# A change to a kernel

A Trainium2 kernel in Tile. Each change is traced through the code before it is run; then its result is given, and at the end why.

## The inputs

From the reference program:

~~~python
D_MODEL = 2048
BATCH = 1
SEQ = 256
DEPTH = 2
HEAD_DIM = 128
N_HEADS_BRANCH = 4
BRANCH_WIDTH = N_HEADS_BRANCH * HEAD_DIM
N_BRANCHES = 4
MIX_WIDTH = N_BRANCHES * BRANCH_WIDTH
MLA_Q_RANK = 384
MLA_KV_RANK = 256
MLA_NOPE = 128
MLA_ROPE = 64
MLA_V = 128
ROPE_THETA = 10000.0
DILATED_PATTERNS = ((128, 1), (512, 4), (2048, 16))
IDX_HEADS = 16
IDX_DIM = 64
TOPK_MAX = 256
DIFF_QK_DIM = HEAD_DIM // 2
REL_BUCKETS = 32
REL_MAX_DIST = 2048
N_BIAS_HEADS = 3 * N_HEADS_BRANCH
Q_BLOCK = 128
NORM_EPS = 1e-6
NEG_INF = -1e30
IN_SPLITS = (
    ("a_cq", MLA_Q_RANK), ("a_ckv", MLA_KV_RANK), ("a_krope", MLA_ROPE),
    ("b_q", BRANCH_WIDTH), ("b_k", BRANCH_WIDTH), ("b_v", BRANCH_WIDTH),
    ("c_q", BRANCH_WIDTH), ("c_k", BRANCH_WIDTH), ("c_v", BRANCH_WIDTH),
    ("c_qidx", IDX_HEADS * IDX_DIM), ("c_kidx", IDX_DIM), ("c_widx", IDX_HEADS),
    ("d_q", BRANCH_WIDTH), ("d_k", BRANCH_WIDTH), ("d_v", BRANCH_WIDTH),
    ("gate", MIX_WIDTH),
)
def setup_inputs(seed: int = 0) -> dict:
    key = jax.random.key(seed)
    ks = jax.random.split(key, 20)
    f32 = jnp.float32
    def nrm(k, shape, s):
        return jax.random.normal(k, shape, f32) * s
    def gain(k, shape):
        return 1.0 + 0.05 * jax.random.normal(k, shape, f32)
    return {
        "x": nrm(ks[0], (BATCH, SEQ, D_MODEL), 1.0),
        "c": nrm(ks[1], (BATCH, D_MODEL), 1.0),
        "w_ada": nrm(ks[2], (DEPTH, D_MODEL, 3 * D_MODEL), 0.5 * D_MODEL ** -0.5),
        "b_ada": nrm(ks[3], (DEPTH, 3 * D_MODEL), 0.02),
        "g_pre": gain(ks[4], (DEPTH, D_MODEL)),
        "g_post": gain(ks[5], (DEPTH, D_MODEL)),
        "w_in": nrm(ks[6], (DEPTH, D_MODEL, IN_WIDTH), D_MODEL ** -0.5),
        "g_q_a": gain(ks[7], (DEPTH, MLA_Q_RANK)),
        "w_uq_a": nrm(ks[8], (DEPTH, MLA_Q_RANK, N_HEADS_BRANCH * (MLA_NOPE + MLA_ROPE)), MLA_Q_RANK ** -0.5),
        "g_kv_a": gain(ks[9], (DEPTH, MLA_KV_RANK)),
        "w_ukv_a": nrm(ks[10], (DEPTH, MLA_KV_RANK, N_HEADS_BRANCH * (MLA_NOPE + MLA_V)), MLA_KV_RANK ** -0.5),
        "lam_q1": nrm(ks[11], (DEPTH, DIFF_QK_DIM), 0.1),
        "lam_k1": nrm(ks[12], (DEPTH, DIFF_QK_DIM), 0.1),
        "lam_q2": nrm(ks[13], (DEPTH, DIFF_QK_DIM), 0.1),
        "lam_k2": nrm(ks[14], (DEPTH, DIFF_QK_DIM), 0.1),
        "g_sub_d": gain(ks[15], (DEPTH, HEAD_DIM)),
        "w_out": nrm(ks[16], (DEPTH, MIX_WIDTH, D_MODEL), MIX_WIDTH ** -0.5),
        "rel_bias": nrm(ks[17], (REL_BUCKETS, N_BIAS_HEADS), 0.5),
    }
def setup_inputs(seed=0):
    import zlib
    import numpy as np
    out = dict(_drawn_inputs(seed))
    spreads = {}
    factors = {'g_q_a': 8.0,
     'g_kv_a': 6.258,
     'lam_q1': 3.455,
     'lam_k1': 3.439,
     'lam_q2': 4.1,
     'lam_k2': 4.663,
     'g_sub_d': 3.466}
    for name, (base, spread) in spreads.items():
        noise = np.random.default_rng([zlib.crc32(name.encode()), seed]).standard_normal(out[name].shape)
        drawn = base * np.exp(spread * noise) if base else spread * noise
        out[name] = __import__('jax').numpy.asarray(drawn.astype(out[name].dtype))
    for name, factor in factors.items():
        out[name] = (out[name] * factor).astype(out[name].dtype)
    return out
~~~

## The kernel

This version passes the check below.

~~~python
import math
from contextlib import ExitStack
import concourse.bass as bass
import concourse.tile as tile
from concourse import mybir
from concourse._compat import with_exitstack
F32 = mybir.dt.float32
F32R = mybir.dt.float32r
AF = mybir.ActivationFunctionType
ALU = mybir.AluOpType
AX = mybir.AxisListType
P = 128
D = 2048
S = 256
T = S // P
KT = D // P
KQ = 4
NL = 2
NH = 4
EPS = 1e-6
NEG = -1e30
MARK = -3e38
QR = 384
GW0 = QR + 16
GW1 = 384
(IDX0, IDX1, B_Q, B_K, B_V, C_Q, C_K, C_V, D_Q, D_K, D_V, GATE) = range(12)
LAT_Q, LAT_KV = -2, -1
C_ID, C_COS, C_SIN, C_MASK, C_HOT, C_ADD, C_END = (0, 128, 384, 640, 896, 1280, 1664)
PACE = {"open": 0, "phase1": 1.75, "phase": 1.7, "last": 1.25, "gate0": 0.5, "gate1": 1.75, "gate2": 1.75, "gate3": 1.75, "d": 1.0, "out": 1.0, "next": 1}
UNIT = {"b": 2, "early": 0, "a": 1, "c": 0, "d": 2}
PRIO = {"b": 0, "a": 50, "c": 50, "d": 0}
ORDER = ["X1ca2x03", "Xcax1203"]
LEAD = "bd"
EXTRA = 2
PACK = [0, 1]
PHASES = [[[0], [1], [2, 3], [4, 5], [6, 7]], [[0, 1, 2, 3], [4, 5, 6, 7]]]
UPTO = [[None, None, (0, 3), (0, 5), (0, 7)], [None, (1, 7)]]
HEAD = 4
K2 = KT // 2
NORM_ACT = 1
LATE = 6
OWN3 = 1
UNITS_OF = 12
SM_PAR, SM_LAM, SM_END = 16, 196, 708
N_PAR = 90
@with_exitstack
def trunk(ctx: ExitStack, tc: tile.TileContext, a):
    nc = tc.nc
    pool = lambda name, bufs=1, **kw: ctx.enter_context(tc.tile_pool(name=name, bufs=bufs, **kw))
    const = pool("const")
    big = pool("big")
    hp = pool("hp")
    lay = pool("lay")
    qkv = pool("qkv", 2)
    work = pool("work", 4)
    small = pool("small", 4)
    rawp = pool("rawp", 8)
    splp = pool("splp", 3)
    dram = pool("dram", 1, space=bass.MemoryType.DRAM)
    psm = pool("psm", 4, space=bass.MemoryType.PSUM)
    psa = pool("psa", 3, space=bass.MemoryType.PSUM)
    psd = pool("psd", 1, space=bass.MemoryType.PSUM)
    cst = const.tile([P, C_HOT], F32, name="cst")
    sml = const.tile([P, SM_LAM], F32, name="sml")
    nc.sync.dma_start(sml, a["small"][:, 0:SM_LAM])
    c_sb = sml[:, 0:KT]
    xt = [big.tile([P, 4, S], F32, name=f"big{q}") for q in range(KQ)]
    for q in range(KQ):
        nc.sync.dma_start(xt[q], a["xt"][:, 4 * q:4 * q + 4, :])
    nc.scalar.dma_start(cst[:, 0:P], a["cst"][:, 0:P])
    ident = cst[:, C_ID:C_ID + P]
    mhalf = const.tile([P, 8], F32, name="mhalf")
    nc.vector.memset(mhalf, -0.5)
    ones = const.tile([P, P], F32, name="ones")
    nc.vector.memset(ones, 1.0)
    def rsqrt_mean(out, ssq, n, w):
        ms = small.tile([P, 8], F32, name="ms")
        nc.vector.tensor_scalar(ms[:, :w], ssq, 1.0 / n, EPS, op0=ALU.mult, op1=ALU.add)
        nc.gpsimd.tensor_tensor(out, ms[:, :w], mhalf[:, :w], op=ALU.pow)
    sc = const.tile([P, KT], F32, name="sc")
    crep = lay.tile([P, 12 * S], F32, name="strip")[:, 0:32 * KT].rearrange("p (k r) -> p k r", r=32)
    nc.scalar.activation(sc, c_sb, AF.Tanh, scale=0.5)
    nc.vector.scalar_tensor_tensor(sc, sc, 1.0, c_sb, op0=ALU.add, op1=ALU.mult)
    nc.vector.tensor_scalar(sc, sc, 0.5, None, op0=ALU.mult)
    nc.vector.tensor_copy(crep, sc.unsqueeze(2).to_broadcast([P, KT, 32]))
    scb = const.tile([P, D], F32, name="scb")
    def make_row():
        row = a["c_row"]
        nc.gpsimd.dma_start(scb, bass.AP(tensor=row.tensor, offset=row.offset, ap=[[0, P], [1, D]]))
        for q in range(4):
            v = scb[:, 512 * q:512 * (q + 1)]
            th = work.tile([P, 512], F32, name="wk")
            nc.scalar.activation(th, v, AF.Tanh, scale=0.5)
            nc.vector.scalar_tensor_tensor(v, th, 1.0, v, op0=ALU.add, op1=ALU.mult)
    class Ada:
        def __init__(self):
            self.todo, self.loaded = [], []
            self.ps = self.part = None
            self.due = 0.0
            self.pace = self.unit = 0
            self.behind = None
        def load(self):
            li, u, n = self.todo.pop(0)
            w = rawp.tile([P, 1024], F32, name="raw")
            nc.sync.dma_start(w, a["w_ada"][UNITS_OF * li + u - 2, n])
            self.loaded.append((li, u, n, w))
        def sum(self):
            while self.loaded:
                li, u, n, w = self.loaded.pop(0)
                if n == 0:
                    self.part = small.tile([P, 8], F32, name="part")
                with tc.issue_after(self.behind):
                    nc.vector.scalar_tensor_tensor(w, w, 0.5, scb[:, 1024 * (n % 2):1024 * (n % 2 + 1)],
                                                   op0=ALU.mult, op1=ALU.mult, accum_out=self.part[:, n:n + 1])
                if n == 7:
                    self.finish(layers[li], li, u)
        def columns(self, lhs, w, last, n):
            for q in range(4):
                nc.tensor.matmul(self.ps[32 * q:32 * q + 32, 0:n], lhs, w[:, n * q:n * (q + 1)],
                                 start=not self.started, stop=last, tile_position=(0, 32 * q))
            self.started = True
        def opening(self, L, k2):
            for c in range(K2):
                yield
                if c == 0:
                    self.ps, self.started = psd.tile([P, 512], F32, name="ada_ps"), False
                w = rawp.tile([P, 1024], F32, name="raw")
                nc.sync.dma_start(w, a["w_ada0"][k2, c])
                for j in range(2):
                    self.columns(crep[:, 2 * c + j, :], w[:, 512 * j:512 * (j + 1)], 2 * c + j == KT - 1, 128)
            sb = work.tile([P, 512], F32, name="wk")
            nc.vector.transpose(sb[:, 0:128], self.ps[:, 0:128])
            v = sb[:, 0:128].rearrange("p (k r) -> p k r", r=32)[:, :, 0]
            self.modulation(L, k2, v[:, 0:2], v[:, 2:4])
            yield
        def modulation(self, L, k2, shift, scale):
            if k2 == 0:
                L.shift = lay.tile([P, KT], F32, name="shift", bufs=2)
                L.gain = lay.tile([P, KT], F32, name="gain", bufs=2)
            ks = slice(2 * k2, 2 * k2 + 2)
            nc.vector.tensor_add(L.shift[:, ks], shift, L.par[:, 2 * k2:2 * k2 + 2])
            g = L.gain[:, ks]
            nc.vector.scalar_tensor_tensor(g, scale, 1.0, L.par[:, 16 + 2 * k2:18 + 2 * k2],
                                           op0=ALU.add, op1=ALU.add)
            nc.vector.tensor_mul(g, g, L.par[:, 32 + 2 * k2:34 + 2 * k2])
        def finish(self, L, li, u):
            v = small.tile([P, 4], F32, name="parts")
            nc.vector.tensor_add(v, self.part[:, 0:8:2], self.part[:, 1:8:2])
            if u < K2:
                self.modulation(L, u, v[:, 0:2], v[:, 2:4])
            else:
                h, j = (u - K2) // 2, (u - K2) % 2
                if j == 0:
                    self.gate = small.tile([P, 8], F32, name="gcol", bufs=2)
                gc = self.gate[:, 4 * j:4 * j + 4]
                c0 = 54 + 4 * (u - K2)
                nc.vector.tensor_add(gc, v, L.par[:, c0:c0 + 4])
                nc.vector.tensor_mul(gc, gc, L.par[:, c0 + 16:c0 + 20])
                if j == 1:
                    L.row[h] = row = dram.tile([8, P], F32, name=f"row{li}{h}")
                    nc.gpsimd.dma_start(bass.AP(tensor=row.tensor, offset=row.offset, ap=[[1, P], [P, 8]]), self.gate)
        def stage(self, name, unit):
            self.pace, self.unit = PACE[name], unit
        def add(self, li, u):
            self.todo += [(li, u, n) for n in range(8)]
        def run(self, pace):
            self.sum()
            self.due += pace
            while self.due >= 1 and self.todo and self.todo[0][:2] <= self.limit:
                self.due -= 1
                self.load()
        def until(self, li, u):
            self.sum()
            while self.todo and self.todo[0][:2] <= (li, u):
                self.load()
                if len(self.loaded) == 2:
                    self.sum()
            self.sum()
            self.due = 0.0
    ada = Ada()
    class Layer:
        def __init__(self):
            self.row = [None, None]
            self.xt = None
            self.mix = [None] * 4
        def mixed(self, g):
            if self.mix[g] is None:
                lead = "abcd".index(self.lead)
                self.mix[g] = big.tile([P, 4, S], F32, name=f"big{3 if g == lead else lead if g == 3 else g}")
            return self.mix[g]
        def cols(self, t, c, w):
            return self.x[t][c // 1024][:, c % 1024:c % 1024 + w]
    layers = [Layer() for _ in range(NL)]
    def load_small(li):
        L = layers[li]
        lam = work.tile([P, 4, 64], F32, name="wk")
        nc.gpsimd.dma_start(lam, a["small"][:, SM_LAM + 256 * li:SM_LAM + 256 * (li + 1)])
        pr = lam[:, 0::2, :]
        nc.vector.tensor_mul(pr, pr, lam[:, 1::2, :])
        sm = small.tile([P, 2], F32, name="lamsm")
        nc.vector.tensor_reduce(sm, pr, axis=AX.X, op=ALU.add)
        nc.scalar.activation(sm, sm, AF.Exp)
        L.lam = lay.tile([P, 1], F32, name="lamv", bufs=2)
        lam_init = 0.8 - 0.6 * math.exp(-0.3 * li)
        nc.vector.scalar_tensor_tensor(L.lam, sm[:, 1:2], lam_init, sm[:, 0:1],
                                       op0=ALU.subtract, op1=ALU.subtract)
        L.gsub = lay.tile([P, 2], F32, name="gsub", bufs=2)
        for j in range(2):
            nc.vector.tensor_scalar(L.gsub[:, j:j + 1], L.par[:, 53:54], (1.0 - lam_init) / (1 + j), None, op0=ALU.mult)
    strip = None
    def make_strip():
        nonlocal strip
        strip = lay.tile([P, 12, S], F32, name="strip")
        hot = work.tile([P, 512], F32, name="wk")[0:32, 0:384]
        nc.gpsimd.dma_start(hot, a["cst"][0:32, C_HOT:C_ADD])
        addm = work.tile([P, 512], F32, name="wk")[0:12, 0:384]
        nc.gpsimd.dma_start(addm, a["cst"][0:12, C_ADD:C_END])
        rb = small.tile([32, 12], F32, name="rb", bufs=1)
        nc.gpsimd.dma_start(rb, a["rel_bias"])
        lp = psa.tile([P, 512], F32, name="att")[0:12, 0:384]
        nc.tensor.matmul(lp, rb, hot, start=True, stop=True)
        line = work.tile([P, 512], F32, name="wk")[0:12, 0:384]
        nc.vector.tensor_add(line, lp, addm)
        ld = dram.tile([12, 384], F32, name="line")
        nc.gpsimd.dma_start(ld, line)
        nc.gpsimd.dma_start(strip, bass.AP(tensor=ld.tensor, offset=ld.offset + 1, ap=[[1, P], [384, 12], [1, S]]))
    def strip_of(h0, nh, t):
        return strip[:, h0:h0 + nh, 0:P * (t + 1)][:, :, ::-1]
    def bank():
        return psm.tile([P, 512], F32, name="main")
    def split(src, w, to=None):
        hi, lo = to or (splp.tile([P, 1024], F32R, name=n)[:, :w] for n in ("whi", "wlo"))
        nc.scalar.copy(hi, src)
        ada.behind = nc.vector.tensor_sub(lo, src, hi).ins
        return hi, lo
    def weights(src, w, k2s, own=()):
        left = len(k2s)
        for k2 in k2s:
            raw = rawp.tile([P, 1024], F32, name="raw")[:, :2 * w]
            nc.sync.dma_start(raw, src[k2 // 2][:, 2 * w * (k2 % 2):2 * w * (k2 % 2 + 1)])
            hi, lo = (v.rearrange("p (a b) -> p a b", a=2) for v in split(raw, 2 * w, own[-left] if left <= len(own) else None))
            left -= 1
            for i in range(2):
                yield 2 * k2 + i, hi, lo, i
            if k2 % 2 or len(k2s) == 1:
                ada.run(ada.pace)
    def mm3(out, sh, sl, mh, ml, first, last):
        kw = dict(skip_group_check=True)
        nc.tensor.matmul(out, sh, mh, start=first, stop=False, **kw)
        nc.tensor.matmul(out, sh, ml, start=False, stop=False, **kw)
        nc.tensor.matmul(out, sl, mh, start=False, stop=last, **kw)
    class Act:
        def __init__(self):
            self.h = [hp.tile([P, 4, S], F32R, name=f"act_hi{q}") for q in range(KQ)]
            self.l = [hp.tile([P, 4, S], F32R, name=f"act_lo{q}") for q in range(KQ)]
        def at(self, kt, ts=slice(0, S)):
            return self.h[kt // 4][:, kt % 4, ts], self.l[kt // 4][:, kt % 4, ts]
    def tok_major(act, src, w, k2s, extra=0, ps=None, span=None, late=0, own=()):
        if ps is None:
            ps = [bank(), bank()]
        k0, k1 = span or (2 * k2s[0], 2 * k2s[-1] + 1)
        def tokens(t, kt, wh, wl, i):
            ah, al = act.at(kt, slice(t * P, (t + 1) * P))
            mm3(ps[t][:, 0:w], ah, al, wh[:, i, 0:w], wl[:, i, 0:w], kt == k0, kt == k1)
        held = []
        for n, (kt, wh, wl, i) in enumerate(weights(src, w + extra, k2s, own)):
            if n >= KT - late:
                held.append((kt, wh, wl, i))
                tokens(0, *held[-1])
                continue
            for t in range(T):
                tokens(t, kt, wh, wl, i)
            if extra:
                mm3(ps[0][0:extra, 256:512], wh[:, i, w:w + extra], wl[:, i, w:w + extra],
                    *act.at(kt), False, kt == k1)
        for x in held:
            tokens(1, *x)
        return ps
    def feat_major(act, src, k2s):
        ps = [bank(), bank()]
        k0, k1 = 2 * k2s[0], 2 * k2s[-1] + 1
        for kt, wh, wl, i in weights(src, 512, k2s):
            for m in range(4):
                ms = slice(m * P, (m + 1) * P)
                mm3(ps[m // 2][:, m % 2 * S:(m % 2 + 1) * S], wh[:, i, ms], wl[:, i, ms], *act.at(kt), kt == k0 and m % 2 == 0, kt == k1)
        return ps
    def latent(L, g, k2s, **kw):
        if g == LAT_Q:
            return tok_major(L.act, a["w_g0"][L.li], GW0, k2s, **kw)
        return tok_major(L.act, a["w_g1"][L.li], 256, k2s, GW1 - 256, **kw)
    def project(L, g, k2s, old=None):
        if g in (LAT_Q, LAT_KV):
            ps = latent(L, g, k2s)
        elif g in (B_V, C_V, D_V):
            ps = tok_major(L.act, a["w_g"][L.li, g], 512, k2s)
        else:
            ps = feat_major(L.act, a["w_g"][L.li, g], k2s)
        put(L, g, ps, k2s[0] > 0, old)
    def put(L, g, ps, add, old=None):
        dst = L.dest[g]
        for t, w in enumerate({LAT_Q: (GW0, GW0), LAT_KV: (512, 256)}.get(g, (512, 512))):
            d = dst[t] if g == LAT_KV else dst[:, t, :]
            if add:
                nc.vector.tensor_add(d, d if old is None else old[:, t, :], ps[t][:, :w])
            else:
                nc.scalar.copy(d, ps[t][:, :w])
    def norm_row(L, t):
        ssp = small.tile([P, 4], F32, name="ssp")
        jk = bank()
        for h in range(4):
            nc.scalar.activation(jk, L.cols(t, 512 * h, 512), AF.Square, accum_out=ssp[:, h:h + 1])
        ss = small.tile([P, 1], F32, name="ss")
        nc.vector.tensor_reduce(ss, ssp, axis=AX.X, op=ALU.add)
        rms_row(L, t, ss)
    def norm_rows_of_turned(L):
        acc = work.tile([P, 2, S], F32, name="on", bufs=1)
        for k2 in range(K2):
            sq = work.tile([P, 2, S], F32, name="wk") if k2 else acc
            nc.scalar.activation(sq, L.xt[k2 // 2][:, 2 * (k2 % 2):2 * (k2 % 2) + 2, :], AF.Square)
            if k2:
                nc.vector.tensor_add(acc, acc, sq)
        rs = []
        for t in range(T):
            rs.append(bank()[:, 0:1])
            for j in range(2):
                nc.tensor.matmul(rs[t], acc[:, j, t * P:(t + 1) * P], ones[:, 0:1], start=j == 0, stop=j == 1)
        yield
        for t in range(T):
            rms_row(L, t, rs[t])
        yield
    def rms_row(L, t, ss):
        rstd = small.tile([P, 1], F32, name="rstd")
        rsqrt_mean(rstd, ss, D, 1)
        if t == 0:
            L.rrow = lay.tile([P, S], F32, name="rrow")
        dg = work.tile([P, 512], F32, name="wk")[:, 0:P]
        nc.vector.tensor_scalar(dg, ident, rstd, None, op0=ALU.mult)
        rp = bank()[:, 0:P]
        nc.tensor.matmul(rp, ones, dg, start=True, stop=True)
        nc.scalar.copy(L.rrow[:, t * P:(t + 1) * P], rp)
    def turned(L, k2):
        tp = psa.tile([P, 2, S], F32, name="att")
        for t in range(T):
            for j in range(2):
                kt = 2 * k2 + j
                nc.tensor.transpose(tp[:, j, t * P:(t + 1) * P], L.cols(t, kt * P, P), ident)
        return tp
    def modulated(L, k2):
        if L.xt is not None:
            tp = L.xt[k2 // 2][:, 2 * (k2 % 2):2 * (k2 % 2) + 2, :]
        else:
            tp = L.tp.pop(0) if L.tp else turned(L, k2)
        full = work.tile([P, 2, S], F32, name="wk")
        for j in range(2):
            kt = 2 * k2 + j
            f, shift = full[:, j, :], L.shift[:, kt:kt + 1]
            hi, lo = L.act.at(kt)
            nc.vector.scalar_tensor_tensor(f, tp[:, j, :], L.gain[:, kt:kt + 1], L.rrow,
                                           op0=ALU.mult, op1=ALU.mult)
            nc.scalar.activation(hi, f, AF.Identity, bias=shift)
            done = nc.vector.scalar_tensor_tensor(lo, f, shift, hi, op0=ALU.add, op1=ALU.subtract)
        ada.behind = done.ins
    UNITS = ((0, (0, 1, 2, 3)), (1, (0, 1)), (1, (2, 3)))
    def scaled(out, src, by):
        if NORM_ACT:
            nc.scalar.activation(out, src, AF.Copy, scale=by)
        else:
            nc.vector.tensor_scalar(out, src, by, None, op0=ALU.mult)
    def exps(lg, nh, sw):
        mx = small.tile([P, 4], F32, name="mx", bufs=8)
        sm = small.tile([P, 4], F32, name="sm", bufs=8)
        nc.vector.tensor_reduce(mx[:, :nh], lg, axis=AX.X, op=ALU.max)
        nc.vector.tensor_scalar(mx[:, :nh], mx[:, :nh], -1.0, None, op0=ALU.mult)
        for i in range(nh):
            nc.scalar.activation(lg[:, i, :], lg[:, i, :], AF.Exp, bias=mx[:, i:i + 1],
                                 accum_out=sm[:, i:i + 1])
        return sm
    def transposed(pr):
        tp = psa.tile([P, 512], F32, name="att")
        for b in range(4):
            nc.tensor.transpose(tp[:, b * P:(b + 1) * P], pr[:, b * P:(b + 1) * P], ident)
        pt = work.tile([P, 512], F32, name="pt", bufs=2)
        nc.scalar.copy(pt, tp)
        return pt
    def attention(L, qk, v, scale, bias, base, gated=False):
        units = []
        for (t, heads), lgt in zip(UNITS, L.spare):
            ada.run(ada.unit)
            nh, sw = len(heads), P * (t + 1)
            ps = psa.tile([P, 512], F32, name="att")
            lv = ps.rearrange("p (h s) -> p h s", h=nh)
            qk(lv, t, heads, sw)
            lg = lgt.rearrange("p (h s) -> p h s", h=nh)
            nc.vector.scalar_tensor_tensor(lg, lv, scale, bias(t, heads), op0=ALU.mult, op1=ALU.add)
            units.append((t, heads, nh, sw, lgt, lg))
        for t, heads, nh, sw, lgt, lg in units:
            sm = exps(lg, nh, sw)
            rc = small.tile([P, 4], F32, name="rc")
            nc.vector.reciprocal(rc[:, :nh], sm[:, :nh])
            for i in range(nh):
                scaled(lg[:, i, :], lg[:, i, :], rc[:, i:i + 1])
            pt = transposed(lgt)
            po = psa.tile([P, 512], F32, name="att")
            for i, h in enumerate(heads):
                for st in range(t + 1):
                    b = i * (t + 1) + st
                    nc.tensor.matmul(po[:, i * P:(i + 1) * P], v[:, st, h * P:(h + 1) * P],
                                     pt[:, b * P:(b + 1) * P], start=st == 0, stop=st == t)
            m = L.mixed(base)[:, heads[0]:heads[0] + nh, t * P:(t + 1) * P]
            ov = po[:, 0:nh * P].rearrange("p (h s) -> p h s", h=nh)
            if gated:
                nc.vector.scalar_tensor_tensor(m, ov, 0.5, m, op0=ALU.mult, op1=ALU.mult)
            else:
                nc.scalar.copy(m, ov)
    def strip_bias(h0):
        def bias(t, heads):
            return strip_of(h0 + heads[0], len(heads), t)
        return bias
    def plain_qk(q, k):
        def qk(lv, t, heads, sw):
            for i, h in enumerate(heads):
                nc.tensor.matmul(lv[:, i, :], q[:, h, t * P:(t + 1) * P], k[:, h, 0:sw], start=True, stop=True)
        return qk
    def swapped(dst, src, n):
        for b in range(0, n, 32):
            nc.scalar.copy(dst[b:b + 32], src[b ^ 32:(b ^ 32) + 32])
    def rope(dsts, plain, swap, n):
        tmp = work.tile([P, 512], F32, name="wk")
        nc.vector.tensor_mul(tmp[:n, 0:256], swap, cst[:n, C_SIN:C_SIN + S])
        nc.vector.tensor_mul(tmp[:n, 256:512], plain, cst[:n, C_COS:C_COS + S])
        for dst in dsts:
            nc.vector.tensor_add(dst, tmp[:n, 0:256], tmp[:n, 256:512])
    def latents(L):
        L.lat = (qkv.tile([P, 5, S], F32R, name="lat_hi", bufs=1), qkv.tile([P, 5, S], F32R, name="lat_lo", bufs=1))
        L.kidx = qkv.tile([P, S], F32, name="kidx", bufs=1)
        L.wid = qkv.tile([P, T, 16], F32, name="wid", bufs=1)
        L.kr = qkv.tile([P, 2, S], F32, name="kr", bufs=1)
        nc.gpsimd.memset(L.kr, 0.0)
        lq, lkv = L.dest[LAT_Q], L.dest[LAT_KV]
        nc.vector.tensor_scalar(L.wid, lq[:, :, QR:GW0], 1.0 / 32.0, None, op0=ALU.mult)
        for src, w, k0, g0 in (((lq[:, 0, :], lq[:, 1, :]), QR, 0, 48), (lkv, 256, 3, 51)):
            n = w // P
            ss = small.tile([P, 2], F32, name="ss")
            rstd = small.tile([P, 2], F32, name="rstd")
            for t in range(T):
                jk = work.tile([P, 512], F32, name="wk")
                nc.scalar.activation(jk[:, :w], src[t][:, 0:w], AF.Square, accum_out=ss[:, t:t + 1])
            rsqrt_mean(rstd, ss, w, 2)
            for t in range(T):
                xt = work.tile([P, 512], F32, name="wk")
                nc.vector.tensor_scalar(xt[:, :w], src[t][:, 0:w], rstd[:, t:t + 1], None, op0=ALU.mult)
                tp = psa.tile([P, 512], F32, name="att")
                for j in range(n):
                    nc.tensor.transpose(tp[:, j * P:(j + 1) * P], xt[:, j * P:(j + 1) * P], ident)
                for j in range(n):
                    hi, lo = (v[:, k0 + j, t * P:(t + 1) * P] for v in L.lat)
                    src_j, g = tp[:, j * P:(j + 1) * P], L.par[:, g0 + j:g0 + j + 1]
                    nc.scalar.activation(hi, src_j, AF.Copy, scale=g)
                    nc.vector.scalar_tensor_tensor(lo, src_j, g, hi, op0=ALU.mult, op1=ALU.subtract)
        e0 = lkv[0][:, 256:512]
        for r in range(2):
            nc.vector.tensor_copy(L.kidx[64 * r:64 * r + 64, :], e0[64:P, :])
        if PACK[L.li]:
            kk = big.tile([P, 2, 512], F32R, name="big2")
            L.kparts = kk[:, 0, 0:S], kk[:, 1, 0:S]
            nc.scalar.copy(L.kparts[0], L.kidx)
            nc.vector.tensor_sub(L.kparts[1], L.kidx, L.kparts[0])
        sw = work.tile([P, 512], F32, name="wk")[0:64, 0:256]
        swapped(sw, e0, 64)
        rope((L.kr[0:64, 0, :], L.kr[64:P, 1, :]), e0[0:64, :], sw, 64)
    def branch_a(L, gated):
        (lh, ll), kr = L.lat, L.kr
        qn = qkv.tile([P, 4, S], F32, name="q")
        kn = qkv.tile([P, 4, S], F32, name="k")
        va = qkv.tile([P, T, 512], F32, name="v")
        qr = qkv.tile([P, 2, S], F32, name="qr", bufs=1)
        def up(src, w, n):
            raw = rawp.tile([P, 1024], F32, name="raw")[:, :w]
            nc.sync.dma_start(raw, src)
            return [v.rearrange("p (k c) -> p k c", k=n) for v in split(raw, w)]
        def feat(out, wh, wl, c, k0, n, first):
            for kt in range(n):
                mm3(out, wh[:, kt, c:c + P], wl[:, kt, c:c + P], lh[:, k0 + kt, :], ll[:, k0 + kt, :],
                    first and kt == 0, kt == n - 1)
        wh, wl = up(a["w_uq"][L.li, 0], 768, 3)
        rp = bank().rearrange("p (j s) -> p j s", j=2)
        for j in range(2):
            feat(rp[:, j, :], wh, wl, j * P, 0, 3, j == 0)
        sw = work.tile([P, 2, S], F32, name="wk")
        swapped(sw, rp, P)
        for j in range(2):
            rope((qr[:, j, :],), rp[:, j, :], sw[:, j, :], P)
        for g in range(2):
            qp = bank().rearrange("p (j s) -> p j s", j=2)
            wh, wl = up(a["w_uq"][L.li, 1 + g], 768, 3)
            for i in range(2):
                feat(qp[:, i, :], wh, wl, i * P, 0, 3, i == 0)
            nc.scalar.copy(qn[:, 2 * g:2 * g + 2, :], qp)
        wh, wl = up(a["w_ukv"][L.li, 0], 1024, 2)
        for j in range(2):
            kp = bank().rearrange("p (j s) -> p j s", j=2)
            for i in range(2):
                feat(kp[:, i, :], wh, wl, (2 * j + i) * P, 3, 2, i == 0)
            nc.scalar.copy(kn[:, 2 * j:2 * j + 2, :], kp)
        wh, wl = up(a["w_ukv"][L.li, 1], 1024, 2)
        for t in range(T):
            vp = bank()
            ts = slice(t * P, (t + 1) * P)
            for kt in range(2):
                mm3(vp, lh[:, 3 + kt, ts], ll[:, 3 + kt, ts], wh[:, kt, :], wl[:, kt, :], kt == 0, kt == 1)
            nc.scalar.copy(va[:, t, :], vp)
        def qk(lv, t, heads, sw):
            for i, h in enumerate(heads):
                nc.tensor.matmul(lv[:, i, :], qn[:, h, t * P:(t + 1) * P], kn[:, h, 0:sw], start=True, stop=False)
                nc.tensor.matmul(lv[:, i, :], qr[:, h // 2, t * P:(t + 1) * P], kr[:, h % 2, 0:sw],
                                 start=False, stop=True)
        def bias(t, heads):
            return cst[:, C_MASK + P * (1 - t):C_MASK + S].unsqueeze(1).to_broadcast(
                [P, len(heads), P * (t + 1)])
        attention(L, qk, va, 192.0 ** -0.5, bias, 0, gated)
    def index_scores(L, g):
        qi = L.dest[IDX0 + g].rearrange("p t (a s) -> p (t a) s", a=2)
        sc, kidx, wid = L.sc, L.kidx, L.wid
        if g == 0:
            for t in range(T):
                nc.vector.tensor_copy(sc[t], cst[:, C_MASK + P * (1 - t):C_MASK + S])
        if PACK[L.li]:
            qp = big.tile([P, 2, 4, P], F32R, name="big3")
            for r in range(2):
                own, other = (slice(64 * v, 64 * v + 64) for v in (r, 1 - r))
                nc.scalar.copy(qp[own, r], qi[own, :, P:S])
                nc.vector.tensor_sub(qp[other, r], qi[own, :, P:S], qp[own, r])
        for t in range(T):
            ada.run(ada.unit)
            sw = P * (t + 1)
            for jp in range(2):
                for r in range(2):
                    rs = slice(64 * r, 64 * r + 64)
                    dp = psa.tile([P, 512], F32, name="att")
                    for u in range(2):
                        out = dp[:, u * sw:(u + 1) * sw]
                        if t == 0 or not PACK[L.li]:
                            nc.tensor.matmul(out, qi[rs, 2 * jp + u, t * P:(t + 1) * P], kidx[rs, 0:sw], start=True, stop=True)
                        else:
                            for part in range(2):
                                nc.tensor.matmul(out, qp[:, r, 2 * jp + u, :], L.kparts[part], start=part == 0, stop=part == 1)
                    rl = work.tile([P, 512], F32, name="wk")
                    nc.scalar.activation(rl[:, 0:2 * sw], dp[:, 0:2 * sw], AF.Relu)
                    for u in range(2):
                        h = g * 8 + (2 * jp + u) * 2 + r
                        nc.vector.scalar_tensor_tensor(sc[t], rl[:, u * sw:(u + 1) * sw],
                                                       wid[:, t, h:h + 1], sc[t],
                                                       op0=ALU.mult, op1=ALU.add)
    def index_select(L):
        for t in range(T):
            s = L.sc[t]
            for _ in range(S // 4 // 8):
                m8 = small.tile([P, 8], F32, name="m8")
                nc.vector.max(m8, s)
                nc.vector.match_replace(s, m8, s, MARK)
            nc.vector.tensor_scalar(s, s, -2e38, NEG, op0=ALU.is_gt, op1=ALU.mult)
            for h in range(NH):
                nc.gpsimd.tensor_add(L.cb[t][:, h, :], strip_of(4 + h, 1, t)[:, 0, :], s)
    def branch_d(L, gated):
        q, k, v = heads_of(L, (D_Q, D_K, D_V))
        units = []
        for n, (t, heads) in enumerate(UNITS):
            ada.run(ada.unit)
            nh, sw = len(heads), P * (t + 1)
            lps = [psa.tile([P, 512], F32, name="att").rearrange("p (h s) -> p h s", h=nh) for _ in range(2)]
            for i, h in enumerate(heads):
                for half in range(2):
                    rs = slice(64 * half, 64 * half + 64)
                    nc.tensor.matmul(lps[half][:, i, :], q[rs, h, t * P:(t + 1) * P], k[rs, h, 0:sw],
                                     start=True, stop=True)
            es = L.spare4[2 * n:2 * n + 2]
            lgs = [e.rearrange("p (h s) -> p h s", h=nh) for e in es]
            for half in range(2):
                nc.vector.scalar_tensor_tensor(lgs[half], lps[half], 0.125, strip_bias(8)(t, heads),
                                               op0=ALU.mult, op1=ALU.add)
            units.append((t, heads, nh, sw, es[0], lgs))
        for t in range(T):
            on = work.tile([P, 512], F32, name="on", bufs=1)
            ssq = small.tile([P, 4], F32, name="dss")
            rst = small.tile([P, 4], F32, name="drs")
            r1s = small.tile([P, 4], F32, name="dr1")
            for tt, heads, nh, sw, e, lgs in units:
                if tt != t:
                    continue
                sms = [exps(lg, nh, sw) for lg in lgs]
                hs = slice(heads[0], heads[0] + nh)
                nc.vector.reciprocal(r1s[:, hs], sms[0][:, :nh])
                r2 = small.tile([P, 4], F32, name="rc")
                nc.vector.reciprocal(r2[:, :nh], sms[1][:, :nh])
                cf = small.tile([P, 4], F32, name="cf")
                nc.vector.scalar_tensor_tensor(cf[:, :nh], r2[:, :nh], L.lam[:, 0:1], sms[0][:, :nh],
                                               op0=ALU.mult, op1=ALU.mult)
                for i in range(nh):
                    nc.vector.scalar_tensor_tensor(lgs[0][:, i, :], lgs[1][:, i, :], cf[:, i:i + 1],
                                                   lgs[0][:, i, :], op0=ALU.mult, op1=ALU.add)
                pt = transposed(e)
                po = psa.tile([P, 512], F32, name="att")
                for i, h in enumerate(heads):
                    for st in range(t + 1):
                        b = i * (t + 1) + st
                        nc.tensor.matmul(po[:, i * P:(i + 1) * P], pt[:, b * P:(b + 1) * P],
                                         v[:, st, h * P:(h + 1) * P], start=st == 0, stop=st == t)
                for i, h in enumerate(heads):
                    nc.scalar.activation(on[:, h * P:(h + 1) * P], po[:, i * P:(i + 1) * P], AF.Copy,
                                         scale=r1s[:, h:h + 1])
            jk = work.tile([P, 512], F32, name="wk")
            for h in range(NH):
                nc.scalar.activation(jk[:, h * P:(h + 1) * P], on[:, h * P:(h + 1) * P], AF.Square,
                                     accum_out=ssq[:, h:h + 1])
            rsqrt_mean(rst, ssq, P, 4)
            for h in range(NH):
                nc.vector.tensor_scalar(on[:, h * P:(h + 1) * P], on[:, h * P:(h + 1) * P], rst[:, h:h + 1],
                                        None, op0=ALU.mult)
            tp = psa.tile([P, 512], F32, name="att")
            for h in range(NH):
                nc.tensor.transpose(tp[:, h * P:(h + 1) * P], on[:, h * P:(h + 1) * P], ident)
            m = L.mixed(3)[:, :, t * P:(t + 1) * P]
            tv = tp.rearrange("p (h s) -> p h s", h=NH)
            if gated:
                nc.vector.scalar_tensor_tensor(m, tv, L.gsub[:, 1:2], m, op0=ALU.mult, op1=ALU.mult)
            else:
                nc.scalar.activation(m, tv, AF.Copy, scale=L.gsub[:, 0:1])
    QKV = {"b": (B_Q, B_K, B_V), "c": (C_Q, C_K, C_V), "d": (D_Q, D_K, D_V)}
    def buffers(L):
        acc = lay.tile([P, 2 * GW0 + 768], F32, name="lat_acc")
        idx = lay.tile([P, D], F32, name="idx")
        L.spare = [acc[:, 512 * j:512 * (j + 1)] for j in range(3)]
        L.spare4 = [idx[:, 512 * j:512 * (j + 1)] for j in range(4)] + L.spare[:2]
        idx = idx.rearrange("p (g t c) -> p g t c", g=2, t=2)
        L.dest = {LAT_Q: acc[:, 0:2 * GW0].rearrange("p (t c) -> p t c", t=2),
                  LAT_KV: (acc[:, 2 * GW0:2 * GW0 + 512], acc[:, 2 * GW0 + 512:]),
                  IDX0: idx[:, 0], IDX1: idx[:, 1]}
        cbuf = lay.tile([P, 1920], F32, name="cbuf")
        L.sc = [cbuf[:, 1536:1664], cbuf[:, 1664:1920]]
        L.cb = [cbuf[:, 0:512].rearrange("p (h s) -> p h s", h=NH),
                cbuf[:, 512:1536].rearrange("p (h s) -> p h s", h=NH)]
    def qkv_buffers(L, gs):
        for g, n in zip(gs, "qkv"):
            L.dest[g] = qkv.tile([P, 2, 512], F32, name=n)
    def heads_of(L, gs):
        q, k = (L.dest[g].rearrange("p t (a s) -> p (t a) s", a=2) for g in gs[:2])
        return q, k, L.dest[gs[2]]
    def after(L, g):
        if g == LAT_KV:
            latents(L)
        elif g == IDX0:
            index_scores(L, 0)
        elif g == IDX1:
            index_scores(L, 1)
            index_select(L)
        elif g == (B_V if L.lead == "b" else D_V):
            (branch_b if L.lead == "b" else branch_d)(L, False)
    def branch_b(L, gated):
        q, k, v = heads_of(L, (B_Q, B_K, B_V))
        attention(L, plain_qk(q, k), v, P ** -0.5, strip_bias(0), 1, gated)
    def branch_c(L, gated):
        q, k, v = heads_of(L, (C_Q, C_K, C_V))
        attention(L, plain_qk(q, k), v, P ** -0.5,
                  lambda t, heads: L.cb[t][:, heads[0]:heads[0] + len(heads), :], 2, gated)
    def gate(L, g, first=False):
        gp = feat_major(L.act, a["w_g"][L.li, GATE + g], range(K2))
        for b in range(2):
            th = work.tile([P, 2, S], F32, name="wk")
            gv = gp[b].rearrange("p (j s) -> p j s", j=2)
            m = L.mixed(g)[:, 2 * b:2 * b + 2, :]
            nc.scalar.activation(th, gv, AF.Tanh, scale=0.5)
            if first:
                nc.vector.scalar_tensor_tensor(m, th, 1.0, gv, op0=ALU.add, op1=ALU.mult)
            else:
                nc.vector.scalar_tensor_tensor(th, th, 1.0, gv, op0=ALU.add, op1=ALU.mult)
                nc.vector.scalar_tensor_tensor(m, th, 0.5, m, op0=ALU.mult, op1=ALU.mult)
    def layer(li):
        L = layers[li]
        L.li = li
        if li == 1:
            ada.until(1, 3)
        else:
            with tc.manual_schedule(engines={mybir.EngineType.PE}):
                units, norm = ada.opening(L, 0), norm_rows_of_turned(L)
                for steps, then in ((3, True), (3, True), (3, False)):
                    for _ in range(steps):
                        next(units)
                    if then:
                        next(norm)
        L.act = Act()
        buffers(L)
        L.lead, other = LEAD[li], "bd".replace(LEAD[li], "")
        first = (LAT_Q, LAT_KV, IDX0, IDX1) + QKV[L.lead] + QKV["c"]
        qkv_buffers(L, QKV[L.lead])
        qkv_buffers(L, QKV["c"])
        begun = {}
        for n, k2s in enumerate(PHASES[li]):
            end = n == len(PHASES[li]) - 1
            upto = None if end else UPTO[li][n + 1]
            if li == 0 and n < 2:
                ada.stage("phase" if n else "open", 0)
            else:
                ada.stage(("last", "next")[li] if end else ("phase", "phase1")[li], UNIT["early"] if end and li == 0 else 0)
            ada.limit = upto or (1, UNITS_OF)
            if li == 1 and n == 0:
                lat = [[bank(), bank()] for _ in range(2)]
                for kq in range(2):
                    half = [2 * kq, 2 * kq + 1]
                    for k2 in half:
                        modulated(L, k2)
                    for ps, g in zip(lat, first):
                        latent(L, g, half, ps=ps, span=(0, 7))
            else:
                lat = []
                for k2 in k2s:
                    modulated(L, k2)
            if li == 0 and n == 0:
                nc.sync.dma_start(cst[:, P:C_HOT], a["cst"][:, P:C_HOT])
            if li == 0 and n == 2:
                make_strip()
            if li == 0 and n == 0:
                units = ada.opening(L, 1)
                with tc.manual_schedule(engines={mybir.EngineType.PE}):
                    for g, steps in zip(first[:HEAD], (1, 2, 3, 3)):
                        project(L, g, k2s)
                        for _ in range(steps):
                            next(units)
                make_row()
                continue
            for i, g in enumerate(first):
                if lat:
                    put(L, g, lat.pop(0), False)
                else:
                    project(L, g, [0, 1] if li == 0 and n == 1 and i >= HEAD else k2s)
                if end:
                    after(L, g)
            if not end:
                for g in begun:
                    project(L, g, k2s)
                if li == 0 and n - 1 < EXTRA:
                    g = QKV[other][3 - n]
                    begun[g] = L.dest[g] = big.tile([P, 2, 512], F32, name=f"big{n - 1}")
                    project(L, g, range(k2s[-1] + 1))
                ada.until(*upto)
        seen = {"abcd".index(L.lead)}
        for e in ORDER[li]:
            if e == "X":
                if li == 0:
                    ada.stage("d", 0)
                qkv_buffers(L, QKV[other])
                for g in QKV[other]:
                    if g in begun:
                        project(L, g, PHASES[0][-1], begun[g])
                    else:
                        project(L, g, range(K2))
            elif e in "acx":
                e = other if e == "x" else e
                g = "abcd".index(e)
                if li == 0:
                    ada.unit = UNIT[e]
                gated = g in seen
                with tc.high_priority(PRIO[e] if gated else 0):
                    (branch_a, branch_b, branch_c, branch_d)[g](L, gated)
                seen.add(g)
                ada.unit = 0
            else:
                if li == 0:
                    ada.stage("gate" + e, 0)
                g = int(e)
                gate(L, g, g not in seen)
                seen.add(g)
        act = Act()
        for kt in range(0, KT, 2):
            hi, lo = (v[kt // 4][:, kt % 4:kt % 4 + 2, :] for v in (act.h, act.l))
            m = L.mixed(kt // 4)[:, kt % 4:kt % 4 + 2, :]
            nc.scalar.copy(hi, m)
            nc.vector.tensor_sub(lo, m, hi)
        ada.until(li, UNITS_OF - 1)
        gg = []
        for h in range(2):
            gg.append(qkv.tile([P, 1024], F32, name="qk"[h]))
            row = L.row[h]
            nc.gpsimd.dma_start(gg[h], bass.AP(tensor=row.tensor, offset=row.offset, ap=[[0, P], [1, 1024]]))
        if li == 0:
            ada.stage("out", 0)
        x = [[big.tile([P, 1024], F32, name=f"big{2 * t + h}") for h in range(2)] for t in range(T)]
        for t in range(T):
            for h in range(2):
                nc.sync.dma_start(x[t][h], (a["x"] if li == 0 else x_dram)[t * P:(t + 1) * P, 1024 * h:1024 * (h + 1)])
        last = li == NL - 1
        if not last:
            layers[li + 1].x = x
        ssy = small.tile([P, T, 4], F32, name="ssy", bufs=1)
        ygs = []
        for n in range(4):
            late, own = 0, ()
            if n == 3:
                late = LATE
                own = [[qkv.tile([P, 5, S], F32R, name=f"lat_{v}", bufs=1).rearrange("p k s -> p (k s)")[:, 0:1024]
                        for v in ("hi", "lo")]]
                sp = lay.tile([P, D], F32R, name="idx")
                own.append([sp[:, 0:1024], sp[:, 1024:2048]])
                if OWN3:
                    own.insert(0, [lay.tile([P, 2 * GW0 + 768], F32R, name="lat_acc")[:, 0:1024],
                                   lay.tile([P, 1920], F32R, name="cbuf")[:, 0:1024]])
            ps = tok_major(act, a["w_out"][li, n], 512, range(K2), late=late, own=own)
            yg = qkv.tile([P, T, 512], F32, name="vqkv"[n])
            ygs.append(yg)
            for t in range(T):
                jk = work.tile([P, 512], F32, name="wk")
                nc.scalar.activation(jk, ps[t], AF.Square, accum_out=ssy[:, t, n:n + 1])
                nc.vector.tensor_mul(yg[:, t, :], ps[t], gg[n // 2][:, 512 * (n % 2):512 * (n % 2) + 512])
                if n < 3:
                    continue
                ss = small.tile([P, 1], F32, name="ss")
                rstd = small.tile([P, 1], F32, name="rstd")
                nc.vector.tensor_reduce(ss, ssy[:, t, :], axis=AX.X, op=ALU.add)
                rsqrt_mean(rstd, ss, D, 1)
                for m in range(4):
                    cs = slice(512 * m, 512 * (m + 1))
                    xs = x[t][m // 2][:, 512 * (m % 2):512 * (m % 2) + 512]
                    nc.vector.scalar_tensor_tensor(xs, ygs[m][:, t, :], rstd, xs, op0=ALU.mult, op1=ALU.add)
                    if last:
                        nc.sync.dma_start(a["out"][t * P:(t + 1) * P, cs], xs)
                if not last:
                    if t == 1:
                        layers[li + 1].tp = [turned(layers[li + 1], k2) for k2 in range(3)]
                    norm_row(layers[li + 1], t)
                    for h in range(2):
                        nc.sync.dma_start(x_dram[t * P:(t + 1) * P, 1024 * h:1024 * (h + 1)], x[t][h])
    x_dram = dram.tile([S, D], F32, name="x_mid")
    for li in range(NL):
        layers[li].par = sml[:, SM_PAR + N_PAR * li:SM_PAR + N_PAR * (li + 1)]
        load_small(li)
    layers[0].xt = xt
    ada.pace = 0
    for u in range(2, K2):
        ada.add(0, u)
    for li in range(NL):
        if li == 0:
            for l, u in (*((0, u) for u in range(K2, UNITS_OF)), *((1, u) for u in range(UNITS_OF))):
                ada.add(l, u)
        layer(li)
def _constants():
    import numpy as np
    f = np.float32
    c = np.zeros((P, C_END), f)
    c[:, C_ID:C_ID + P] = np.eye(P, dtype=f)
    half = 32
    inv = (f(10000.0) ** (-np.arange(half, dtype=f) / f(half))).astype(f)
    ang = np.arange(S, dtype=f)[None, :] * inv[:, None]
    c[:, C_COS:C_COS + S] = np.tile(np.cos(ang), (4, 1))
    c[:, C_SIN:C_SIN + S] = np.tile(np.concatenate([-np.sin(ang), np.sin(ang)]), (2, 1))
    p, j = np.arange(P)[:, None], np.arange(S)[None, :]
    c[:, C_MASK:C_MASK + S] = np.where(p + P - j >= 0, 0.0, NEG)
    off = np.arange(384) - P
    n = np.maximum(off, 0)
    nf = np.maximum(n, 16).astype(f)
    large = 16 + (np.log(nf / f(16)) / f(math.log(2048 / 16)) * f(16)).astype(np.int32)
    bucket = np.where(n < 16, n, np.minimum(large, 31))
    c[bucket, C_HOT + np.arange(384)] = 1.0
    mult = (off <= 128).astype(int) + (off % 4 == 0) + (off % 16 == 0)
    with np.errstate(divide="ignore"):
        lnm = np.where(mult > 0, np.log(np.maximum(mult, 1)), NEG)
    c[0:4, C_ADD:C_END] = np.where(off >= 0, lnm, NEG)
    c[4:12, C_ADD:C_END] = np.where(off >= 0, 0.0, NEG)
    return c
def _layout(i):
    import numpy as np
    i = {k: np.asarray(v) for k, v in i.items()}
    w = i["w_in"]
    col = lambda lo, hi: w[:, :, lo:hi]
    pack = lambda m: np.ascontiguousarray(
        m.reshape(NL, KQ, 4, P, m.shape[2]).transpose(0, 1, 3, 2, 4)).reshape(NL, KQ, P, 4 * m.shape[2])
    kv = np.concatenate([col(384, 640), col(640, 704), col(4800, 4864)], axis=2)
    starts = [704, 1216, 1728, 2240, 2752, 3264, 4880, 5392, 5904] + [6416 + 512 * g for g in range(4)]
    groups = [col(3776, 4288), col(4288, 4800)] + [col(b, b + 512) for b in starts]
    r = {}
    r["w_g0"] = pack(np.concatenate([col(0, QR), col(4864, 4880)], axis=2))
    r["w_g1"] = pack(kv)
    r["w_g"] = np.ascontiguousarray(np.stack([pack(g) for g in groups], axis=1))
    r["w_out"] = np.ascontiguousarray(
        np.stack([pack(i["w_out"][:, :, 512 * n:512 * (n + 1)]) for n in range(4)], axis=1))
    wa = i["w_ada"].reshape(NL, 2, 1024, 3, KT, P)
    ss = wa[:, :, :, 0:2].reshape(NL, 2, 1024, 2, K2, 2, P).transpose(0, 4, 3, 5, 1, 6, 2).reshape(NL, K2, 8, P, 1024)
    gt = wa[:, :, :, 2].reshape(NL, 2, 1024, 4, 4, P).transpose(0, 3, 4, 1, 5, 2).reshape(NL, 4, 8, P, 1024)
    r["w_ada"] = np.ascontiguousarray(np.concatenate([ss, gt], axis=1).reshape(NL * UNITS_OF, 8, P, 1024)[2:])
    ss = i["w_ada"][0].reshape(D, 3, D)[:, 0:2, 0:512].reshape(K2, 2, P, 2, 2, 2, 4, 32)
    r["w_ada0"] = np.ascontiguousarray(ss.transpose(4, 0, 2, 1, 6, 3, 5, 7)).reshape(2, K2, P, 1024)
    cols = lambda v: v.reshape(NL, -1, P).transpose(0, 2, 1)
    b = i["b_ada"].reshape(NL, 3, D)
    par = [cols(b[:, 0]), cols(b[:, 1]), cols(i["g_pre"]), cols(i["g_q_a"]), cols(i["g_kv_a"]), cols(i["g_sub_d"])]
    par += [cols(b[:, 2]), cols(i["g_post"]), np.zeros((NL, P, 4), np.float32)]
    par = np.concatenate(par, axis=2)
    r["c_row"] = np.ascontiguousarray(i["c"].reshape(D))
    uq = i["w_uq_a"].reshape(NL, QR, NH, 192)
    uq = np.concatenate([uq[..., :128].reshape(NL, QR, 512), uq[..., 128:].reshape(NL, QR, 256)], axis=2)
    uq = uq.reshape(NL, 3, P, 3, 256)[:, :, :, [2, 0, 1]].transpose(0, 3, 2, 1, 4)
    r["w_uq"] = np.ascontiguousarray(uq).reshape(NL, 3, P, 768)
    ukv = i["w_ukv_a"].reshape(NL, 2, P, NH, 2, 128).transpose(0, 4, 2, 1, 3, 5)
    r["w_ukv"] = np.ascontiguousarray(ukv).reshape(NL, 2, P, 1024)
    lam = np.stack([i["lam_q1"], i["lam_k1"], i["lam_q2"], i["lam_k2"]], axis=1)
    lam = np.broadcast_to(lam[:, None], (NL, P, 4, 64)).reshape(NL, P, 256)
    r["small"] = np.ascontiguousarray(
        np.concatenate([i["c"].reshape(KT, P).T, par[0], par[1], lam[0], lam[1]], axis=1))
    r["x"] = np.ascontiguousarray(i["x"].reshape(S, D))
    r["xt"] = np.ascontiguousarray(r["x"].reshape(S, KT, P).transpose(2, 1, 0))
    r["rel_bias"] = np.ascontiguousarray(i["rel_bias"])
    r["cst"] = _constants()
    return r
def kernel(**inputs):
    import numpy as _np
    import concourse.bacc as _bacc
    import concourse.tile as _tile
    from concourse import mybir as _mybir
    from concourse.bass_utils import run_bass_kernel_spmd as _run
    nc = _bacc.Bacc("TRN2", target_bir_lowering=False, num_devices=1)
    arrays, aps = {}, {}
    for name, arr in _layout(inputs).items():
        arrays[f"in_{name}_dram"] = arr
        aps[name] = nc.dram_tensor(f"in_{name}_dram", arr.shape, _mybir.dt.from_np(arr.dtype),
                                   kind="ExternalInput").ap()
    aps["out"] = nc.dram_tensor("out_0_dram", (S, D), _mybir.dt.float32, kind="ExternalOutput").ap()
    with _tile.TileContext(nc, schedule_with_timeline_sim=True) as tc:
        trunk(tc, aps)
    r = _run(nc, [arrays], core_ids=[0])
    return r.results[0]["out_0_dram"].reshape(1, S, D)
~~~

## The check

Each version is built for the chip and then run in the instruction-level simulator with its race detector on. The run must end, and the outputs must be finite and agree with the reference within bounds. A version can fail by a data race, a semaphore race, a deadlock, NaN or inf, wrong values, a read of memory that it has not written, or a refusal by the build. The simulator fills memory that was never written with NaN and refuses most reads of bytes that still belong to an earlier tile. Tile gives a tile its slot at its first write; tiles of one tag take their slots in the order in which the code first writes them, while other ready work may be reordered; a deadlock over slots is found when the kernel is built.

## Change 1, to the kernel above

~~~diff
--- before.py
+++ after.py
@@ -151,14 +151,18 @@
             else:
                 h, j = (u - K2) // 2, (u - K2) % 2
                 if j == 0:
-                    self.gate = small.tile([P, 8], F32, name="gcol", bufs=2)
+                    self.gate = small.tile([P, 32], F32, name="gcol", bufs=2)
+                    nc.gpsimd.memset(self.gate, 0.0)
                 gc = self.gate[:, 4 * j:4 * j + 4]
                 c0 = 54 + 4 * (u - K2)
                 nc.vector.tensor_add(gc, v, L.par[:, c0:c0 + 4])
                 nc.vector.tensor_mul(gc, gc, L.par[:, c0 + 16:c0 + 20])
                 if j == 1:
-                    L.row[h] = row = dram.tile([8, P], F32, name=f"row{li}{h}")
-                    nc.gpsimd.dma_start(bass.AP(tensor=row.tensor, offset=row.offset, ap=[[1, P], [P, 8]]), self.gate)
+                    turn = small.tile([P, 32], F32, name="grow", bufs=2)
+                    nc.vector.transpose(turn, self.gate)
+                    L.row[h] = row = dram.tile([8, 4, 32], F32, name=f"row{li}{h}")
+                    for q in range(4):
+                        nc.gpsimd.dma_start(row[:, q, :], turn[32 * q:32 * q + 8, :])
         def stage(self, name, unit):
             self.pace, self.unit = PACE[name], unit
         def add(self, li, u):
~~~

### Trace

1. Hunk by hunk. The "gcol" tile grows from [P, 8] to [P, 32] F32 (pool `small`, bufs=2), and `nc.gpsimd.memset(self.gate, 0.0)` is added at j == 0. At j == 1 a new tile `turn` [P, 32], tag "grow", bufs=2, is written by `nc.vector.transpose(turn, self.gate)`. The DRAM tile `row{li}{h}` changes shape from [8, P] to [8, 4, 32], still 1024 elements. One transposing DMA becomes four, each `row[:, q, :]` from `turn[32 * q:32 * q + 8, :]`.

2. What does the old row hold? The old DMA writes element (p, k) of the gate to offset p + 128k. So row[128k + p] = gate[p, k], for k in 0..7.

3. What does the new row hold? The Trainium skill's VectorE page says the DVE transpose works on independent 32×32 blocks. The input [128, 32] has four blocks, one per partition quadrant q. Hence turn[32q + k, r] = gate[32q + r, k]. The DMA for q takes partitions 32q..32q+7, k = 0..7, and writes row[k, q, r] at offset 128k + 32q + r. For q=0, k=0, r=5: offset 5 = gate[5, 0]. For q=2, k=3, r=7: 384+64+7 = 455, p = 71, 128·3+71 = 455. For q=3, k=7, r=31: 896+96+31 = 1023 = gate[127, 7]. The mapping is identical.

4. Does the block layout agree with a use that already works? In `opening`, `nc.vector.transpose(sb[:, 0:128], self.ps[:, 0:128])` is followed by a view `(k r)` with r = 32 at index 0. There each quadrant q of ps holds its 128 output columns, repeated over 32 rows; after the transpose sb[32q + i, 32k] = ps[32q, 32k + i]. That is the in-place block form, matching step 3.

5. Is every transposed byte written? The transpose reads gate[:, 0:32]. Columns 0:8 come from the tensor_add/tensor_mul pairs at j=0 and j=1; columns 8:32 come only from the memset, which covers the whole tile. No NaN or unwritten read arises.

6. Could the memset on GpSimd land after the vector writes of columns 0:4? Both touch the same tile; the WAW dependency on `self.gate` is tracked, so the vector add waits on the memset. The gate also persists across finish calls between j=0 and j=1, units 8→9 and 10→11. With `bufs=2` the next gcol is first written at u=10, which takes the other slot. At layer 1, u=8 reuses the slot of layer 0's h=0, whose last reader is now the transpose of u=9, long emitted. No cycle of slots.

7. "grow" slots: h=0 and h=1 of layer 0 take two, layer 1 h=0 waits for the four DMAs of layer 0 h=0. Those DMAs depend only on the transpose and the fresh DRAM tile. Nothing they wait on depends on later vector work.

8. Does `tc.issue_after(self.behind)` entangle the new instructions? `self.finish` is called after the `with` block closes, by indentation, so the transpose gains no such edge.

9. Operand legality: transpose is F32 SBUF to F32 SBUF, both 128 by 32, dimensions multiples of 32; the passing F32 use reads PSUM, while the skill lists this path as ending in SBUF, with SBUF → SBUF as its form. Memset on GpSimd into SBUF is legal. The DMA source starts at partition 32q with 8 partitions and a contiguous 32 elements; the destination is [8, 32] with steps 128 and 1. Partition comes from dim 0 only. Shapes match: indexing `row[:, q, :]` gives [8, 32].

10. Is the reader's view of the row still right? `bass.AP(tensor=row.tensor, offset=row.offset, ap=[[0, P], [1, 1024]])` needs flat storage of 1024 elements; [8, 4, 32] row-major supplies it. The `row.tensor`/`row.offset` attributes were used on another 2-D DRAM tile, and `x_dram` is sliced directly, so both access forms occur on DRAM tiles. Does the reader wait for all four writes? Each covers a disjoint part of the tile, and the read overlaps all four; dependency tracking goes by the tile's accesses, so all four completion waits are formed. The read is emitted after `ada.until(li, UNITS_OF - 1)`, so L.row[h] exists.

11. Space: gcol grows by 2·(128−32) = 192 bytes per partition, grow adds 256, so 448 bytes more if slots pad only to 32 bytes. The base total includes big 32 KiB, hp 32, rawp 32, splp 24, const about 14, lay about 12+6+7.5+8+1, qkv about 24+10+1+2+2+2 and work about 8+4+4, plus small. In bytes: big 4·4096·... each is [4·256]·4 = 4096, four give 16384; hp 8·4096 = 32768; rawp 32768; splp 24576; const 3584+784+32+512+64+8192 = 13168; lay 12288+6272+8192+7680+1024+272 = 35728; qkv q,k,v 24576, lat 10240, kidx 1024, wid 128, kr 2048, qr 2048 = 40064; work 8192+2048+4096 = 14336. The sum is 209792, and small adds roughly 20 tags.

12. Against about 208 KiB, about 3,000 bytes remain before small. The sum needs the padding of small tiles to 32 bytes. Correction to step 11: sml pads to 800, so const is 13184; shift and gain 256, lamv 64, gsub 64 make lay 35840. The total is 16384+32768+32768+24576+13184+35840+40064+14336 = 209920. Small: eleven ordinary four-slot tags (ms, part, parts, lamsm, ssp, ss, rstd, rc, m8, dss, drs) 1408, dr1 and cf 256, mx and sm 512, gcol 64, rb 64, ssy 32, in all 2336. The old total is 212256; the new one is 212704, below about 212,800 by about 100 bytes. It fits on this count.

13. Engine neighbours: the memset sits on GpSimd among the pow ops and DMA issues; its reader is on VectorE, behind a tracked wait. Values are pure moves of F32 data, so precision does not change.

14. Weighing: no certain fault appears. The riskiest accesses are the four quadrant DMAs, closed by the index identity of step 3, and the tight space, closed by the about 100 bytes left in step 12. The forecast is a pass, with the remaining doubt on the space limit.

Verdict before the run: it passes the check (chance of passing: 88 in 100).

### Result

The version passed the check. It also gave the right result on a Trainium2 chip.

## Why change 1 passed

A near version read memory that it had not written, or went out of bounds:

~~~text
RuntimeError: Attempt to read data for sbuf tensor gcol_3306 (id: 477) accessed memory that's partially uninitialized
~~~

From that version to this one:

~~~diff
--- before.py
+++ after.py
@@ -153,4 +153,5 @@
                 if j == 0:
                     self.gate = small.tile([P, 32], F32, name="gcol", bufs=2)
+                    nc.gpsimd.memset(self.gate, 0.0)
                 gc = self.gate[:, 4 * j:4 * j + 4]
                 c0 = 54 + 4 * (u - K2)
~~~

The easiest place to break is the read `nc.vector.transpose(turn, self.gate)`. It takes all 32 columns of the gate tile, while the `tensor_add`/`tensor_mul` pairs on `gc` write only columns 0:8. The line `nc.gpsimd.memset(self.gate, 0.0)` writes the other 24 columns, and Tile's write-after-write dependency keeps it ahead of the `gc` writes.

The near version lacks exactly that line, and its message names a tile of the tag `gcol` as "partially uninitialized". That settles the deciding rule, which comes from the checker: every byte that `nc.vector.transpose` reads must have been written, even if its result is never used. The DMAs would not have stored those 24 columns. The transpose puts column k of a quadrant on partition 32q + k, and `turn[32 * q:32 * q + 8, :]` takes only k = 0 to 7.

The values hold because the Trainium skill's VectorE page describes the transpose as independent 32×32 blocks. So gate[32q + r, k] goes to row offset 128k + 32q + r, the same offset that the old pattern `ap=[[1, P], [P, 8]]` gave it. The broadcast read of 1024 elements therefore sees the same row.

The trace in hindsight. The forecast was right. Step 5 decided it: the transpose reads columns 8:32 and only the memset writes them. Step 3 closes the values; its offsets 5, 455 and 1023 recount correctly. Step 11 is false in four places of its first listing and in one term of its byte sum. "big 32 KiB" should be 16384 bytes, as its own later sum has it. "work about 8+4+4" should be 8+2+4 KiB, since "on" has one buffer of 2048 bytes. "const about 14" should be about 13 KiB, since its own sum gives 13168 bytes. "qkv about 24+10+1+2+2+2" has one 2 too many, since beside the 1 KiB of "kidx" only "kr" and "qr" take 2 KiB each and "wid" takes 128 bytes. In the byte sum, the 272 of `lay` should be 280 before padding (shift 128, gain 128, lamv 8, gsub 16); step 12 replaces it with the padded 384. Step 12's totals recount to 209920, 2336, 212256 and 212704, with about 100 bytes left of about 212,800. That margin rested on an assumed 32-byte padding and a usable size that the skill gives as approximate; the pass settles the fit, not the exact margin. Step 10 assumed `row.tensor` and `row.offset` work on a 3-D DRAM tile; the build and run settle that.

To carry over. When a narrow tile is widened to meet a 32×32 block transpose, check that every column the transpose reads is written first, including those whose results are discarded, and recompute each stored offset against the old layout.
